# A change to a kernel

A Trainium2 kernel in raw Bass. Each change is traced through the code before it is run; then its result is given, and at the end why.

## The inputs

From the reference program:

~~~python
D_MODEL = 2048
BATCH = 1
SEQ = 256
DEPTH = 1
DEC_BATCH = 8
DEC_SEQ = 8
PAST_LEN = 1024
PAGE_SIZE = 128
HEAD_DIM = 64
ATT_HEADS = (D_MODEL // 2) // HEAD_DIM
ATT_GROUPS = ATT_HEADS // 4
ATT_HPG = ATT_HEADS // ATT_GROUPS
ATT_WIDTH = ATT_HEADS * HEAD_DIM
KV_WIDTH = ATT_GROUPS * HEAD_DIM
N_BRANCH = 3
CMP_BLOCK = 32
CMP_STRIDE = 16
CMP_RATIO = CMP_BLOCK // CMP_STRIDE
CMP_HIDDEN = 256
SEL_BLOCK = 64
N_SEL = 8
WINDOW = 512
Q_BLOCK = 128
HG_KEY = 128
HG_VAL = 128
HG_HEADS = (D_MODEL // 2) // HG_VAL
HG_WIDTH = HG_HEADS * HG_VAL
HG_CHUNK = 64
MIX_WIDTH = ATT_WIDTH + HG_WIDTH
D_FF = 256 * ((8 * D_MODEL // 3 + 255) // 256)
N_BUCKETS = 32
MAX_DISTANCE = 1024
EPS = 1e-6
IN_SPLITS = (ATT_WIDTH, 2 * N_BRANCH * KV_WIDTH, N_BRANCH * ATT_HEADS,
             HG_HEADS * HG_KEY, HG_HEADS * HG_KEY, HG_WIDTH, HG_WIDTH)
D_IN = sum(IN_SPLITS)
kernel_name = 'nsa_hgrn2_macaron_decode_step'
~~~

The reference program's inputs, by name, type and shape:

~~~text
x_prompt: float32 [1, 256, 2048]
x_sample: float32 [8, 8, 2048]
cache_cmp_kv: float32 [1, 80, 128, 2, 4, 64]
cache_slc_kv: float32 [1, 80, 128, 2, 4, 64]
state_win_kv: float32 [1, 8, 512, 2, 4, 64]
state_hgrn: float32 [1, 8, 8, 128, 128]
page_table: int32 [8, 8]
rel_bias_table: float32 [32, 16]
hgrn_lower_bound: float32 [2, 1024]
norm_ffn1: float32 [1, 2048]
w_ffn1_gate_up: float32 [1, 2048, 11264]
w_ffn1_down: float32 [1, 5632, 2048]
norm_mix: float32 [1, 2048]
w_in: float32 [1, 2048, 6704]
q_norm: float32 [1, 4, 4, 64]
k_norm: float32 [1, 3, 4, 64]
w_cmp1: float32 [1, 2, 2, 1024, 256]
b_cmp1: float32 [1, 2, 256]
w_cmp2: float32 [1, 2, 256, 64]
b_cmp2: float32 [1, 2, 64]
attn_out_norm: float32 [1, 1024]
hgrn_out_norm: float32 [1, 8, 128]
w_out: float32 [1, 2048, 2048]
norm_ffn2: float32 [1, 2048]
w_ffn2_gate_up: float32 [1, 2048, 11264]
w_ffn2_down: float32 [1, 5632, 2048]
~~~

## The kernel

This version passes the check below. Parts that the changes do not touch are left out, as marked.

~~~python
from contextlib import ExitStack
import numpy as np
import concourse.bass as bass
from concourse import mybir
F32 = mybir.dt.float32
F32R = mybir.dt.float32r
I32 = mybir.dt.int32
ALU = mybir.AluOpType
ACT = mybir.ActivationFunctionType
AX = mybir.AxisListType
P = 128
D = 2048
KT = D // P
TP, NB, TS = 256, 8, 8
T = TP + NB * TS
# ... lines 16 to 25 left out
HG = 8
# ... lines 27 to 60 left out
def build(nc, io, scr):
    ctx = ExitStack()
    with ctx:
        BASE = 16512
        KB = 1024
        def at(name, off, shape, dt=F32):
            n = 4
            for d in shape[1:]:
                n *= d
            assert off * KB + n <= 207.8 * KB, (name, off, n)
            return nc.alloc_sbuf_tensor_at(name, shape, dt, offset=BASE + -(-int(off * KB) // 32) * 32)
# ... lines 72 to 175 left out
        knb = at("knb", 105.25, [P, 2, 80])
        psm = at("psm", 105.875, [P, 80])
        pcn = at("pcn", 106.1875, [P, 64])
        pg = at("pg", 106.4375, [64, P])
        st_s = [at(f"st_s{k}", 106.9375 + 0.1875 * k, [P, 40]) for k in range(2)]
        scr17 = at("scr17", 107.3125, [P, 2, 17])
        k_win = at("k_win", 14.125, [P, 4, 256])
        k_sel = at("k_sel", 188.125, [P, NPG, 256])
        s_v = at("s_v", 18.125, [P, 12, 256])
        pts = at("pts", 30.125, [P, 12 * P])
        vnb = at("vnb", 186.4375, [80, 256])
        pts_b = at("pts_b", 187.4375, [P, P])
        hk = at("hk", 188.125, [P, HG, T])
        seg = at("seg", 198.125, [P, T])
        ebl = at("ebl", 199.375, [P, HG, NB])
        ebc = at("ebc", 199.625, [P, 4, HG])
        st = at("st", 201.125, [P, HG, P])
        ors = at("ors", 205.125, [P, T])
# ... lines 194 to 201 stand in the diff
        dq_ = at("dq", 180.125, [P, 2, HG, 64])
        qi_ = at("qi", 184.125, [P, 2, HG, 64])
        osq_h = at("osq_h", 188.125, [P, 2, T])
        ort_h = at("ort_h", 190.625, [P, 2, T])
        ors_h = at("ors_h", 193.125, [P, 2, T])
        s0 = [at(f"s0_{k}", off, [P, NB, P]) for k, off in enumerate((116.125, 120.125, 132.125, 136.125))]
        oraw = at("oraw", 76.125, [P, 4, D // 2])
        ohi = at("ohi", 108.125, [P, 2, D // 2], F32R)
        olo = at("olo", 124.125, [P, 2, D // 2], F32R)
        block = ctx.enter_context(nc.Block())
        X = lambda a: a.rearrange("p a b -> p (a b)")
        gu = lambda f, g: dict(kind="gu", f=f, g=g, n=2 * FG, body=4, size=D, m=P)
        dn = lambda f, g: dict(kind="dn", f=f, g=g, n=2 * KT, body=8, size=HALF * P, m=P)
        phases = [ph(0, g) for g in range(GROUPS) for ph in (gu, dn)]
        phases += [dict(kind="in", n=N_IN, body=1, size=KT * 48, last=True)]
        phases += [ph(1, g) for g in range(GROUPS) for ph in (gu, dn)]
        n = ev = pairs = 0
        for k, ph in enumerate(phases):
# ... lines 220 to 473 left out
        def first_layer(v, half):
            return (w1raw[:, 4 * half:4 * half + 4].rearrange("p j r e -> p (j r e)"),
                    io["w_first"][v, :, 2048 * half:2048 * half + 2048])
        def sync_cached(sp):
# ... lines 478 to 488 left out
            for u in range(UNITS_C):
# ... lines 490 to 493 left out
                if u == 2:
                    for half in range(2):
                        sp.wait_ge(s["w1_lo"], 8)
                        sp.dma_start(*first_layer(1, half)).then_inc(s[f"w1_ld{half}"], 16)
# ... lines 498 to 638 left out
        def in_matmuls(pe, a, half):
            g, m = IN0 + a, in_width(a)
            if half == 0:
# ... lines 642 to 646 left out
            for k in range(KT // 2 * half, KT // 2 * half + KT // 2):
# ... lines 648 to 653 left out
            if half:
# ... lines 655 to 733 left out
        def half_slot(a, half):
            return 2 * (a - A_H) + half
        def pe_in(pe):
            pe.sem_inc(s["s_pv"], 1)
            pe.sem_inc(s["s_sc"], 1)
            for a in range(N_IN):
# ... lines 740 to 745 left out
                    tr.then_inc(s["g_tr"], 1)
                if a in SUM_AT:
                    pe_sums(pe, SUM_AT[a])
                if a in ROW_AT:
                    pe_rows(pe, ROW_AT[a])
                if 8 <= a < 10:
                    pe_compress(pe, 0, a - 8)
                if a == 10:
                    pe.wait_ge(s["nrt"], 2)
                    pe_compress_second(pe, 8, 0, hcp, w2p, 16)
                if 10 <= a < 12:
                    pe_compress(pe, 1, a - 10)
                if a == 11:
                    pe_compress_norm(pe, 4, 16, kq_p)
                if a == 13:
                    pe.wait_ge(s["c_rs"], 5)
                    pe_compress_second(pe, 9, 1, hcp, w2p, 16)
                for half in range(2):
# ... lines 764 to 769 stand in the diff
            for a in range(N_IN):
                if a + 1 < N_IN:
                    in_hi(act, a + 1)
                if a == 1:
                    act_norm(act, 1)
                    act.wait_ge(s["ev"], evicted(0))
                    act.activation(gsig[:, 0:TP], graw[:, 0:TP], ACT.Sigmoid).then_inc(s["g_sig"], 1)
                    act.activation(gsig[:, TP:T].rearrange("q (t b) -> q b t", b=NB),
                                   graw[:, TP:T].rearrange("q (b t) -> q b t", b=NB), ACT.Sigmoid
                                   ).then_inc(s["g_sig"], 1)
                if a == 3:
                    act.wait_ge(s["g_tr"], 1)
                    act.wait_ge(s["x_out"], 64)
                    act.activation(X(gates_p[:, :, :]), bank[7][:, 0:96], ACT.Copy).then_inc(s["g_p"], 1)
                if a in SUM_AT:
                    act_root(act, SUM_AT[a])
                if a + 1 in SUM_AT:
                    act_square(act, SUM_AT[a + 1])
                if a in ROW_AT and ROW_AT[a] % 2 == 0:
                    act_rows(act, ROW_AT[a])
                if a == 9:
                    act_compress(act, 0, 0)
                    act_compress(act, 0, 1)
                if a == 10:
                    act_compress_square(act, 4, 16, kq_p)
                if a == 11:
                    act_compress(act, 1, 0)
                    act_compress(act, 1, 1)
                    act_compress_root(act, 4, 16, kq_p)
                if a == 22:
                    act_bound(act)
                for half in range(2):
                    act_att(act, half_slot(a, half))
                    act_sample(act, half_slot(a, half))
# ... lines 804 to 809 stand in the diff
        def dve_bound(dve, link):
            link(dve.tensor_tensor(lb_t[:, 0, :], lowb[:, 0, :], lowb[:, 1, :], ALU.max))
            link(dve.tensor_tensor(lb_t[:, 1, :], lowb[:, 0, :], lb_t[:, 0, :], ALU.subtract))
            dve.tensor_tensor(lb_t[:, 2, :], lowb[:, 1, :], lb_t[:, 0, :], ALU.subtract).then_inc(s["h_l1"], 1)
        def dve_bound_share(dve, link):
            dve.wait_ge(s["h_l2"], 1)
            link(dve.tensor_tensor(lb_t[:, 3, :], lb_t[:, 1, :], lb_t[:, 2, :], ALU.add))
            link(dve.reciprocal(lb_t[:, 3, :], lb_t[:, 3, :]))
            link(dve.tensor_tensor(lb_t[:, 4, :], lb_t[:, 1, :], lb_t[:, 3, :], ALU.mult))
            dve.tensor_scalar(lb_t[:, 5, :], lb_t[:, 4, :], -1.0, 1.0, ALU.mult, ALU.add).then_inc(s["h_l1"], 1)
        def dve_in(dve, link):
            dve.sem_inc(s["s_add"], 1)
            dve.sem_inc(s["s_o"], 1)
            for a in range(N_IN + 1):
                if a == 1:
                    link(dve.tensor_scalar(gain_q8[:, :], gain_q[:, :], HD ** -0.5, None, ALU.mult))
                    dve_norm(dve, 1)
                if a:
# ... lines 828 to 832 left out
                if a in ROW_AT and ROW_AT[a] % 2:
                    dve_rows(dve, ROW_AT[a])
                if a == 10:
                    dve_compress_bias(dve, 8, 16, kq_p)
                if a == 12:
                    dve_compress_scale(dve, 4, 16, lambda g2: kcp[:, g2, :], kq_p)
                if a == 13:
                    dve_compress_values(dve, 9, 16, 0)
                if a == 14:
                    dve_bound(dve, link)
                if a == 24:
                    dve_bound_share(dve, link)
                for half in range(2):
                    for idx in turned_values(half_slot(a, half))[1:2]:
                        dve_values_turned(dve, idx)
                    if half_slot(a, half) == GATES + 4:
                        dve_gates(dve, link, GATES + 4)
                    dve_att(dve, link, half_slot(a, half))
# ... lines 851 to 856 stand in the diff
            for v in range(2):
                pool.memset(chp_[v][:, :, 64:66], 0.0).then_inc(s["chp_set"], 1)
            for v in range(2):
                pool.wait_ge(s["ev"], evicted(A_CMP + 2 * v + 1))
                for g in range(G):
                    rows = cmpx[64 * (g % 2):64 * (g % 2) + 64, 2 * v + g // 2, 0:TP].rearrange(
                        "p (c j o) -> p j c o", j=8, o=2)
                    for odd in range(2):
                        pool.wait_ge(s["chp_set"], 2 + 8 * v + 2 * g + odd)
                        pool.tensor_copy(chp_[v][64 * odd:64 * odd + 64, :, 16 * g:16 * g + 16], rows[:, :, :, odd]
                                         ).then_inc(s["chp_set"], 1)
                if v == 0:
                    pool.wait_ge(s["g_sig"], 2)
                    pool.dma_start(scr["gates"], gsig[:, TP:T]).then_inc(s["gs_ld"], 16)
                    pool.wait_ge(s["gs_ld"], 16)
                    for k, br in enumerate((1, 2, 0)):
                        pool.dma_start(gates_s[:, k, :], scr["gates"].rearrange("(r h) (t b) -> r (h t) b", r=3, b=NB)[br]
                                       ).then_inc(s["gs_ld"], 16)
# ... lines 875 to 895 left out
        def sync_in(sp):
            for a in range(N_IN):
                g, size = IN0 + a, KT * in_width(a)
                sp.wait_ge(s["lo_ready"], g + (1 if a < 2 else 3))
                sp.dma_start(wraw[:, a % 2, 0:size], io["w_mix"][a - 1] if a else io["w_gate"]).then_inc(s[f"raw{g % RAW}"], 16)
                if a == 5:
                    sp.wait_ge(s["ev"], EV0)
                    for v in range(2):
                        sp.dma_start(w1p[:, v, :, :, :], io["w_cmp1"][0, v].rearrange("r (j p) e -> p r j e", p=P)
                                     ).then_inc(s["w1p_ld"], 16)
                    sp.wait_ge(s["x_out"], 64)
                    sp.dma_start(w2p[:, :, :, :].rearrange("p v t d -> p (v t) d"),
                                 io["w_cmp2"][0].rearrange("v (t p) d -> p (v t) d", p=P)).then_inc(s["w1p_ld"], 16)
                if a == 19:
                    sp.wait_ge(s["c_2"], 10)
                    sp.wait_ge(s["b_out"], 16)
                    sync_bias(sp, 0)
                    for i in range(2):
# ... lines 914 to 921 stand in the diff
                    sync_sample_bias(sp)
# ... lines 923 to 939 stand in the diff
        def bias_ap(offset, ap):
            return bass.AP(tensor=bias_t.tensor, offset=offset, ap=ap)
        def state_in(sp, h):
            if h >= SLOTS:
                sp.wait_ge(s[f"sn_out{h % SLOTS}"], 16 * (h // SLOTS))
            sp.dma_start(s0[h % SLOTS][:, :, :], io["state_hgrn"][0, :, h].rearrange("b d e -> d b e")
                         ).then_inc(s[f"s0_ld{h % SLOTS}"], 16)
        def wait_state(eng, h):
            eng.wait_ge(s[f"s0_ld{h % SLOTS}"], 16 * (h // SLOTS + 1))
        def state_out(sp, h):
# ... lines 950 to 956 stand in the diff
            return (i + 2) % 4
        def out_load(sp, i):
            if i < 4:
                sp.wait_ge(s["lo_ready"], IN0 + N_IN + 3 + i // 2)
            else:
                sp.wait_ge(s["o_lo"], i - 3)
            sp.dma_start(oraw[:, out_buffer(i), :], io["w_mix_out"][i]).then_inc(s[f"o_raw{i % 4}"], 16)
        def mix_sync(sp):
            for i in range(2):
                out_load(sp, i)
            sp.wait_ge(s["s_o"], 4 * NB + 1)
            sp.dma_start(xt[:, :, :], scr["x"]).then_inc(s["xt_ld"], 16)
            for i in range(2, 4):
                out_load(sp, i)
            sp.wait_ge(s["tile_done"], IN0 + N_IN + 2)
            for h in range(SLOTS):
                state_in(sp, h)
            for b in range(BEATS):
                if b == 9:
                    sp.wait_ge(s["h_st"], 4)
                    sp.dma_start(io["o_hgrn_prompt"][0, 0].rearrange("h d e -> d h e"), st[:, :, :]).then_inc(s["y_out"], 16)
                if b >= 11 and b - 11 < HG:
                    state_out(sp, b - 11)
                if b >= 12 and SLOTS <= b - 12 + SLOTS < HG:
# ... lines 981 to 995 stand in the diff
        ev_parity = lambda n, p: (n + 1 - p) // 2
        def att_steps(hs):
            return [(n, hs - START[n]) for n in range(8) if 0 <= hs - START[n] <= values_step(n)]
        def exp_step(n):
            return 2 + UNITS[n][0]
        def turned(n, step):
            k = 2 * (step - exp_step(n) - 2)
            return range(k, min(k + 2, 2 * UNITS[n][0] + 3)) if k >= 0 else range(0)
        def values_step(n):
            return 6 + 2 * UNITS[n][0]
        def buf(a, n):
            return a[:, (n + 1) % 2] if a is sc_ else a[:, n % 2]
        def pe_att_scores(pe, n, p0):
            i, g = UNITS[n]
            nk = P * (i + 1)
            r = slice(64 * (g % 2), 64 * (g % 2) + 64)
            t0 = i * P
            for p in (p0, p0 + 1):
# ... lines 1014 to 1053 left out
        def pe_att(pe, hs):
            for n, step in att_steps(hs):
# ... lines 1056 to 1076 left out
        def act_att(act, hs):
            for n, step in att_steps(hs):
# ... lines 1079 to 1130 left out
            v = sc[:, :, :].rearrange("p h (b k) -> p (h b) k", b=2)[:, :, 0:nk]
            link(dve.tensor_tensor(v, v, stat[:, 48:56].unsqueeze(2).to_broadcast([P, 8, nk]), ALU.mult))
            dve.tensor_tensor(scc[:, :, :], scc[:, :, :], stat[:, 56:60].unsqueeze(2).to_broadcast([P, 4, 16]),
                              ALU.mult).then_inc(s["a_p"], 1)
        def dve_att(dve, link, hs):
            for n, step in att_steps(hs):
                i, g = UNITS[n]
                if (n, step) == (0, 0):
                    dve.wait_ge(s["cpb_ld"], 32)
                    dve.wait_ge(s["g_p"], 1)
                if step == values_step(n):
                    dve.wait_ge(s["a_pv"], n + 1)
                    dve.tensor_copy(q2[64 * (g % 2):64 * (g % 2) + 64, g // 2, :, i * P:(i + 1) * P],
                                    bank[7][0:64, :].rearrange("p (h q) -> p h q", h=4)).then_inc(s["a_o"], 1)
                for k in turned(n, step):
                    if (grp0[n] + k) % 2:
                        evict_att(dve, n, k, dve.tensor_copy)
                if step == exp_step(n) + 1:
# ... lines 1149 to 1155 stand in the diff
            it, piece = sample_piece(hs)
            def scores(o, keys):
                for g2 in range(2):
                    mm = pe.matmul(o[64 * g2:64 * g2 + 64, :], qb[:, g2, :], keys[:, :, g2 * P:(g2 + 1) * P],
                                   start=True, stop=True)
                return mm
            def first(b):
                if b == 0:
                    pe.wait_ge(s["a_add"], 32)
                    pe.wait_ge(s["a_cadd"], 8)
                pe.wait_ge(s["s_st"], 4 * b + 4)
                pe.wait_ge(s["s_kw"], 32 * b + 32)
                pe.wait_ge(s["s_add"], 5 * b + 1)
                for g2 in range(2):
                    mm = pe.matmul(bank[2][64 * g2:64 * g2 + 64, 0:80], qb[:, g2, :], knb[:, g2, :], start=True, stop=True)
                mm.then_inc(s["s_sc5"], 1)
                scores(bank[3], k_win).then_inc(s["s_scw"], 1)
            def group_sums(b):
# ... lines 1174 to 1194 left out
            def values(b):
# ... lines 1196 to 1198 left out
                pe.wait_ge(s["s_o"], 4 * b + 1)
# ... lines 1200 to 1224 left out
        def act_sample(act, hs):
            it, piece = sample_piece(hs)
# ... lines 1227 to 1285 left out
        def sync_values(sp, b):
            sp.wait_ge(s["s_pv"], b + 1)
            if b == 0:
                sp.wait_ge(s["a_pv"], 8)
            for k in range(NPG):
                sp.dma_start(s_v[:, k, :], slc_v[bass.ds(page_of(sp, b, k), 1)].rearrange("n p e -> (n p) e")
                             ).then_inc(s["s_vld"], 16)
            sp.dma_start(s_v[:, NPG:12, :], io["win_v"][b]).then_inc(s["s_vld"], 16)
            for br, src in ((0, io["o_slc_sample"][0, b, :, 1]), (1, io["o_win_sample"][0, b, 512 - TS:512, 1])):
                sp.dma_start(vnb[TS * br:TS * br + TS, :], src.rearrange("t g d -> t (g d)")).then_inc(s["s_vld"], 16)
            sp.dma_start(vnb[16:80, :], scr["vcs"][:, b, :]).then_inc(s["s_vld"], 16)
        def dve_sample(dve, link, hs):
            it, piece = sample_piece(hs)
# ... lines 1299 to 1353 left out
                link(dve.tensor_tensor(st[:, 11:12], st[:, 8:9], gates_s[:, 0, b:b + 1], ALU.mult))
                link(dve.tensor_scalar(psm[:, 0:8], sb[:, 1024:1032], st[:, 11:12], None, ALU.mult))
                dve.tensor_scalar(sb[:, 0:1024], sb[:, 0:1024], st[:, 11:12], None, ALU.mult).then_inc(s["s_p"], 1)
            def turned(b, r):
                dve.wait_ge(s["s_ptr"], 4 * b + r + 1)
                if r == 1:
                    if b == 0:
                        dve.wait_ge(s["a_pv"], 8)
                    dve.wait_ge(s["s_pv"], b + 1)
                    dve.tensor_copy(pts[:, 512:1024], bank[6][:, :]).then_inc(s["s_evd"], 1)
                else:
                    dve.tensor_copy(pts_b[0:80, :], bank[6][0:80, 0:P]).then_inc(s["s_evd"], 1)
            def outputs(b):
                dve.wait_ge(s["s_pv"], b + 2)
                t0 = TP + TS * b
                for par in range(2):
                    r = slice(64 * par, 64 * par + 64)
                    for g2 in range(2):
# ... lines 1372 to 1378 stand in the diff
                link(dve.tensor_copy(bb[:, 1032:1552], bbr[:, 1551:1031:-1]))
                link(dve.tensor_copy(bb[:, 1552:1616], bbr[:, 1552:1616]))
                link(dve.memset(scr17[:, 0, :], HEADS / G + 1.0))
            if piece == 0:
                if it < NB:
                    compressed(it)
                if it:
                    scaled(it - 1)
                if it < NB:
                    shares(it)
            if piece == 1:
                if it < NB:
                    in_window(it)
                if it:
                    turned(it - 1, 1)
                if it < NB:
                    grouped(it)
            if piece == 2:
                if it:
                    turned(it - 1, 3)
                if it < NB:
                    selected(it)
            if piece == 3 and it:
                outputs(it - 1)
        CH, SUB = 64, 16
        NC = TP // CH
        zk = proj[:, T_HF:T_HF + HG, :]
        hb = zk
        flat = lambda a: a.rearrange("p a b -> p (a b)")
        by_seq = lambda a: a.rearrange("p h (b t) -> p h b t", t=TS)
        chunk = lambda c: slice(CH * c, CH * (c + 1))
        def keys_of(c, k):
            if c == NC:
                return dk_[:, c % 2, 0:HG * CH].rearrange("p (h j) -> p h j", h=HG)
            n0, n1 = HG * SUB * k * (k + 1) // 2, HG * SUB * (k + 1) * (k + 2) // 2
            return dk_[:, c % 2, n0:n1].rearrange("p (h j) -> p h j", h=HG)
        def part(c, k):
# ... lines 1416 to 1422 stand in the diff
                act.wait_ge(s["s_st"], 4 * NB)
                act.wait_ge(s["h_l1"], 2)
                act.activation(flat(hk[:, :, :]), flat(zk), ACT.Sigmoid, scale=-1.0).then_inc(s["h_sg"], 1)
                act.wait_ge(s["h_sg"], 1)
                act.activation(flat(zk), flat(zk), ACT.Sigmoid).then_inc(s["h_sg"], 1)
            if hs in (GATES + 2, GATES + 3):
                act.wait_ge(s["h_sg"], 2)
                for h in range(4 * (hs - GATES - 2), 4 * (hs - GATES - 1)):
                    act.activation(proj[:, T_HF + h, :], proj[:, T_HF + h, :], ACT.Ln, scale=lb_t[:, 5, h:h + 1],
                                   bias=lb_t[:, 4, h:h + 1]).then_inc(s["h_ln"], 1)
        def pool_gates(pool):
            pool.wait_ge(s["s_sc"], NB + 1)
            pool.memset(seg[:, :], 1.0).then_inc(s["seg_set"], 1)
            pool.wait_ge(s["seg_set"], 1)
            pool.memset(seg[:, 0:TP:CH], 0.0).then_inc(s["seg_set"], 1)
            pool.memset(seg[:, TP:T:TS], 0.0).then_inc(s["seg_set"], 1)
        def dve_gates(dve, link, hs):
            if hs == GATES + 2:
# ... lines 1441 to 1443 left out
            if hs in (GATES + 3, GATES + 4):
                dve.wait_ge(s["seg_set"], 3)
                for h in range(4 * (hs - GATES - 3), 4 * (hs - GATES - 2)):
                    dve.wait_ge(s["h_ln"], h + 1)
                    dve.tensor_tensor_scan(hb[:, h, :], seg[:, :], hb[:, h, :], 0.0, ALU.mult, ALU.add
                                           ).then_inc(s["h_cum"], 1)
        def turned_values(hs):
            return range(2 * (hs - GATES), 2 * (hs - GATES) + 2) if GATES <= hs < GATES + 3 else ()
        def pe_values_turned(pe, hs):
            for idx in turned_values(hs):
# ... lines 1454 to 1461 left out
                                      proj[:, T_HI + 4 * quad + q, t0:t0 + nt], ident[:, :])
                tr.then_inc(s["hv_tr"], 1)
        def act_values_turned(act, idx):
            i, quad = idx // 2, idx % 2
            nt = TOK[i][1]
            act.wait_ge(s["hv_tr"], idx + 1)
            if idx == 0:
                act.wait_ge(s["s_add"], 5 * NB + 1)
                act.wait_ge(s["s_ptr"], 4 * (NB - 1))
            act.activation(vt[0:nt, i, quad * 512:(quad + 1) * 512], bank[2 + idx % 2][0:nt, :], ACT.Copy
                           ).then_inc(s["hv_eva"], 1)
        def dve_values_turned(dve, idx):
            i, quad = idx // 2, idx % 2
            nt = TOK[i][1]
            dve.wait_ge(s["hv_tr"], idx + 1)
            if idx == 1:
                dve.wait_ge(s["s_ptr"], 4 * (NB - 1))
            dve.tensor_copy(vt[0:nt, i, quad * 512:(quad + 1) * 512], bank[2 + idx % 2][0:nt, :]).then_inc(s["hv_evd"], 1)
# ... lines 1480 to 1485 stand in the diff
                act.activation(osq[:, x % 2, :], mixed(x), ACT.Square).then_inc(s["o_sq"], 1)
            act.wait_ge(s["o_ss"], 8)
            act.activation(ort[:, :], bank[7][:, 0:T], ACT.Sqrt, scale=1.0 / 1024, bias=eps_c[:, 0:1]
                           ).then_inc(s["o_rt"], 1)
        def pe_att_sums(pe):
            for x in range(8):
                pe.wait_ge(s["o_sq"], x + 1)
                pe.matmul(bank[7][:, 0:T], ones[:, :], osq[:, x % 2, :], start=x == 0, stop=x == 7
                          ).then_inc(s["o_ss"], 1)
        def dve_att_scale(dve):
            dve.wait_ge(s["o_rt"], 1)
            dve.reciprocal(ors[:, :], ort[:, :]).then_inc(s["o_rs"], 1)
            dve.wait_ge(s["o_rs"], 1)
            for x in range(8):
                dve.scalar_tensor_tensor(out=mixed(x), in0=mixed(x), scalar=gain_att[:, x:x + 1],
                                         in1=ors[:, :], op0=ALU.mult, op1=ALU.mult).then_inc(s["o_ap"], 1)
        def act_mixed_hi(act, x):
            act.wait_ge(s["o_ap"], x + 1)
# ... lines 1504 to 1507 left out
        def act_out(act, i):
            act.wait_ge(s[f"o_raw{i % 4}"], 16 * (i // 4 + 1))
            if i >= 2:
                act.wait_ge(s["o_done"], i - 1)
            else:
                act.wait_ge(s["tile_done"], IN0 + N_IN + 2)
            act.activation(ohi[:, i % 2, :], oraw[:, out_buffer(i), :], ACT.Copy).then_inc(s["o_hi"], 1)
        def dve_out(dve, i):
            dve.wait_ge(s["o_hi"], i + 1)
            dve.tensor_tensor(olo[:, i % 2, :], oraw[:, out_buffer(i), :], ohi[:, i % 2, :].bitcast(F32), ALU.subtract
                              ).then_inc(s["o_lo"], 1)
        def dve_out_evict(dve, i):
            m = i % KT
            dve.wait_ge(s["o_done"], i + 1)
            if i == 0:
                dve.wait_ge(s["xt_ld"], 16)
            dve.tensor_tensor(xt[:, m, :], xt[:, m, :], bank[i % 2][:, 0:T], ALU.add).then_inc(s["o_ev"], 1)
        def pe_out(pe, i):
            pe.wait_ge(s["o_lo"], i + 1)
            if i >= 2:
                pe.wait_ge(s["o_ev"], i - 1)
            for k in range(8):
                x = 8 * (i // KT) + k
                if i % KT == 0:
                    pe.wait_ge(s["x_lo"], x + 1)
                c = slice(k * P, (k + 1) * P)
                pe.matmul(bank[i % 2][:, 0:T], ohi[:, i % 2, c], xh[:, x, :], start=k == 0, stop=False)
                pe.matmul(bank[i % 2][:, 0:T], ohi[:, i % 2, c], xl[:, x, :], start=False, stop=False)
                mm = pe.matmul(bank[i % 2][:, 0:T], olo[:, i % 2, c], xh[:, x, :], start=False, stop=k == 7)
            mm.then_inc(s["o_done"], 1)
# ... lines 1538 to 1555 left out
        def pe_hgrn_results(pe, c):
            half = 64 * (c % 2)
            r, i = slice(half, half + 64), c // 2
# ... lines 1559 to 1563 left out
            for h in range(HG):
                o = bank[5][:, h * 64:(h + 1) * 64]
                mm = pe.matmul(o, vt[r, i, h * P:(h + 1) * P], am[r, h, :], start=True, stop=c == 0)
# ... lines 1567 to 1575 left out
        def act_decays(act, c):
            for k in range(parts(c)):
                act.wait_ge(s["h_sub"], 5 * c + k + 1)
                for a in (dq_[:, c % 2, :, part(c, k)], keys_of(c, k)):
                    act.activation(a, a, ACT.Exp).then_inc(s["h_exp"], 1)
            act.wait_ge(s["h_sub"], 5 * c + parts(c) + 1)
            act.activation(ks_[:, c % 2], ks_[:, c % 2], ACT.Exp).then_inc(s["h_exp2"], 1)
        def act_carried(act, c):
            if c >= 2:
                act.wait_ge(s["h_op"], c - 1)
            act.activation(qi_[:, c % 2], hb[:, :, chunk(c)], ACT.Exp).then_inc(s["h_exp2"], 1)
            if c < NC:
                act.activation(ebc[:, c, :], hb[:, :, CH * c + CH - 1], ACT.Exp).then_inc(s["h_ebc"], 1)
            else:
                act.activation(ebl[:, :, :], hb[:, :, TP + TS - 1:T:TS], ACT.Exp).then_inc(s["h_ebc"], 1)
        def act_keys(act, c):
            half = 64 * (c % 2) if c < NC else 0
# ... lines 1593 to 1595 left out
            for k in range(2):
                act.activation(kst[half:half + 64, 512 * k:512 * (k + 1)], bank[3 + k][0:64, :], ACT.Copy
# ... lines 1598 to 1604 left out
                last = hb[:, :, CH * c + CH - 1].unsqueeze(2).to_broadcast([P, HG, CH])
                for k in range(CH // SUB):
                    q, nk = part(c, k), SUB * (k + 1)
                    mid = hb[:, :, CH * c + SUB * k + SUB // 2 - 1].unsqueeze(2)
                    dve.tensor_tensor(dq_[:, c % 2, :, q], hb[:, :, CH * c + q.start:CH * c + q.stop],
                                      mid.to_broadcast([P, HG, SUB]), ALU.subtract)
                    dve.tensor_tensor(keys_of(c, k), mid.to_broadcast([P, HG, nk]), hb[:, :, CH * c:CH * c + nk],
                                      ALU.subtract).then_inc(s["h_sub"], 1)
                dve.tensor_tensor(ks_[:, c % 2], last, hb[:, :, tk], ALU.subtract).then_inc(s["h_sub"], 1)
            else:
                mid = hb[:, :, TP + TS // 2 - 1:T:TS].unsqueeze(3).to_broadcast([P, HG, NB, TS])
                last = hb[:, :, TP + TS - 1:T:TS].unsqueeze(3).to_broadcast([P, HG, NB, TS])
                dve.tensor_tensor(by_seq(dq_[:, c % 2]), by_seq(hb[:, :, tk]), mid, ALU.subtract)
                dve.tensor_tensor(by_seq(keys_of(c, 0)), mid, by_seq(hb[:, :, tk]), ALU.subtract).then_inc(s["h_sub"], 1)
                dve.tensor_tensor(by_seq(ks_[:, c % 2]), last, by_seq(hb[:, :, tk]), ALU.subtract).then_inc(s["h_sub"], 1)
        def dve_decayed(dve, link, c):
            for k in range(parts(c)):
                q, d = part(c, k), keys_of(c, k)
                x = slice(CH * c + q.start, CH * c + q.stop)
# ... lines 1624 to 1630 stand in the diff
        def dve_masked(dve, c):
            bk = bank[2][:, :].rearrange("p (h t) -> p h t", h=HG)
            half = 64 * (c % 2)
            if c >= 2:
                dve.wait_ge(s["h_op"], c - 1)
            if c < NC:
                dve.wait_ge(s["h_a"], 4 * c + 4)
                for k in range(CH // SUB):
                    nk, q = SUB * (k + 1), part(c, k)
                    dve.tensor_tensor(am[half:half + nk, :, q], bk[0:nk, :, q],
                                      caus[0:nk, q].unsqueeze(1).to_broadcast([nk, HG, SUB]), ALU.mult
                                      ).then_inc(s["h_am"], 1)
            else:
                dve.wait_ge(s["h_a"], 17)
                dve.tensor_tensor(am[0:64, :, :], bk[0:64, :, :], mask_s[:, :].unsqueeze(1).to_broadcast([64, HG, 64]),
                                  ALU.mult).then_inc(s["h_am"], 1)
        def dve_results(dve, link, c):
            dve.wait_ge(s["h_op"], c + 1)
            dve.tensor_copy(proj[:, T_HI:T_HI + HG, chunk(c)], bank[5][:, :].rearrange("p (h t) -> p h t", h=HG)
# ... lines 1650 to 1665 left out
        def pe_head(pe, h):
# ... lines 1667 to 1674 left out
            pe.matmul(o, vt[0:64, 2, h * P:(h + 1) * P], am[0:64, h, :], start=True, stop=False, skip_group_check=True)
# ... lines 1676 to 1688 left out
        def dve_head(dve, link, h):
# ... lines 1690 to 1697 left out
            for k in range(2):
                half = slot[:, 4 * k:4 * k + 4, :]
                dve.tensor_tensor(half, half, bank[6 + k][:, :].rearrange("p (b e) -> p b e", e=P), ALU.add
# ... lines 1701 to 1716 left out
            pe.wait_ge(s["o_sq"], 8 + h + 1)
            if h >= 2:
                pe.wait_ge(s["o_rt"], 1 + h - 1)
            pe.matmul(bank[3 + h % 2][:, 0:T], ones[:, :], osq_h[:, h % 2, :], start=True, stop=True).then_inc(s["o_ss"], 1)
        def act_head_root(act, h):
            act.wait_ge(s["o_ss"], 8 + h + 1)
            if h >= 2:
                act.wait_ge(s["o_rs"], 1 + h - 1)
            act.activation(ort_h[:, h % 2, :], bank[3 + h % 2][:, 0:T], ACT.Sqrt, scale=1.0 / P, bias=eps_c[:, 0:1]
                           ).then_inc(s["o_rt"], 1)
        def dve_head_scale(dve, link, h):
            dve.wait_ge(s["o_rt"], 1 + h + 1)
            dve.reciprocal(ors_h[:, h % 2, :], ort_h[:, h % 2, :]).then_inc(s["o_rs"], 1)
            dve.wait_ge(s["o_rs"], 1 + h + 1)
            o = mixed(8 + h)
            link(dve.scalar_tensor_tensor(out=o, in0=o, scalar=gain_hg[:, h:h + 1], in1=ors_h[:, h % 2, :],
                                          op0=ALU.mult, op1=ALU.mult))
            dve.tensor_tensor(o, o, proj[:, T_HG + h, :], ALU.mult).then_inc(s["o_ap"], 1)
# ... lines 1735 to 1744 stand in the diff
                        pe_hgrn_scores(pe, b // 2)
                    elif b // 2 < NC:
                        pe_hgrn_results(pe, b // 2)
                elif b - 10 < HG:
                    pe_head(pe, b - 10)
                if b >= 12:
                    pe_head_sum(pe, b - 12)
                if b in OUT_AT:
                    pe_out(pe, OUT_AT[b])
            for i in range(KT, N_OUT):
                pe_out(pe, i)
# ... lines 1756 to 1768 stand in the diff
                if b < 2 * (NC + 1):
                    if b % 2 == 0:
                        if b // 2 < NC:
                            act_decays(act, b // 2 + 1)
                        act_keys(act, b // 2)
                    elif b // 2 < NC:
                        act_carried(act, b // 2 + 1)
                    else:
                        act.activation(flat(proj[:, T_HG:T_HG + HG, :]), flat(proj[:, T_HG:T_HG + HG, :]), ACT.Silu)
                if 0 <= b - 11 < HG:
                    act_head_square(act, b - 11)
                if 0 <= b - 12 < HG:
                    act_head_root(act, b - 12)
                if 0 <= b - 13 < HG:
                    act_mixed_hi(act, 8 + b - 13)
            for i in range(KT, N_OUT):
                if i + 1 < N_OUT:
                    act_out(act, i + 1)
                if i > KT:
                    act_next_x(act, i - KT - 1)
        def act_next_x(act, m):
            act.wait_ge(s["o_ev"], KT + m + 1)
            act_split_x(act, 2, m)
            act.wait_ge(s["nsum"], 2 * KT + m + 1)
            act.activation(sq2[:, m % 4, :], xt[:, m, :], ACT.Square).then_inc(s["nsq"], 1)
# ... lines 1794 to 1805 stand in the diff
                        dve_decays(dve, b // 2 + 1)
                    else:
# ... lines 1808 to 1815 stand in the diff
                        dve_masked(dve, b // 2)
                    elif b // 2 < NC:
                        dve_results(dve, link, b // 2)
                if 0 <= b - 10 < HG:
                    dve_head(dve, link, b - 10)
                if 0 <= b - 12 < HG:
                    dve_head_scale(dve, link, b - 12)
            for i in range(KT, N_OUT):
                dve_out_evict(dve, i - 1)
                if i + 1 < N_OUT:
                    dve_out(dve, i + 1)
                if i >= KT + 2:
                    dve_split_x(dve, 2, i - KT - 2)
            dve_out_evict(dve, N_OUT - 1)
            for m in (KT - 2, KT - 1):
                dve_split_x(dve, 2, m)
        def mix_pool(pool):
            pool_in(pool)
# ... lines 1834 to 1866 left out
        def _(act):
            act.dma_start(onehot[:, :], io["c_onehot"]).then_inc(s["ld_table"], 16)
            act.dma_start(table[0:32, :], io["rel_bias_table"]).then_inc(s["ld_table"], 16)
            for half in range(2):
                act.dma_start(*first_layer(0, half)).then_inc(s[f"w1_ld{half}"], 16)
# ... lines 1872 to 2054 left out
~~~

## The check

Each version is built for the chip and then run in the instruction-level simulator with its race detector on. The run must end, and the outputs must be finite and agree with the reference within bounds. A version can fail by a data race, a semaphore race, a deadlock, NaN or inf, wrong values, a read of memory that it has not written, or a refusal by the build. The simulator fills memory that was never written with NaN and refuses most reads of bytes that still belong to an earlier tile.

## Change 1, to the kernel above

~~~diff
--- before.py
+++ after.py
@@ -194,8 +194,8 @@
         am = at("am", 14.125, [P, HG, 64])
         dk_ = at("dk", 46.125, [P, 2, HG * 160])
         ks_ = at("ks", 66.125, [P, 2, HG, 64])
-        osq = at("osq", 70.125, [P, 2, T])
-        ort = at("ort", 72.625, [P, T])
+        osq = at("osq", 104.125, [P, 2, T])
+        ort = at("ort", 106.625, [P, T])
         vt = at("vt", 92.125, [P, 3, HG * P])
         kst = at("kst", 104.125, [P, HG * P])
         vm_ = at("vm", 140.125, [64, 2, NB, P])
@@ -764,6 +764,8 @@
                     pe_att(pe, half_slot(a, half))
                     pe_sample(pe, half_slot(a, half))
                     pe_values_turned(pe, half_slot(a, half))
+                    if half_slot(a, half) == GATES + 6:
+                        pe_att_sums(pe)
                     in_matmuls(pe, a, half)
             pe_sample(pe, half_slot(N_IN, 0))
         def act_in(act):
@@ -804,6 +806,10 @@
                     for idx in turned_values(half_slot(a, half))[0:1]:
                         act_values_turned(act, idx)
                     act_gates(act, half_slot(a, half))
+                    if half_slot(a, half) == GATES + 5:
+                        act_att_squares(act)
+                        act.wait_ge(s["h_cum"], HG)
+                        act_carried(act, 0)
         def act_bound(act):
             act.wait_ge(s["h_l1"], 1)
             act.activation(flat(lb_t[:, 1:3, :]), flat(lb_t[:, 1:3, :]), ACT.Exp).then_inc(s["h_l2"], 1)
@@ -851,6 +857,9 @@
                     dve_sample(dve, link, half_slot(a, half))
                     if half_slot(a, half) < GATES + 4:
                         dve_gates(dve, link, half_slot(a, half))
+                    if half_slot(a, half) == GATES + 6:
+                        link(dve.memset(am[:, :, :], 0.0))
+                        dve_att_scale(dve)
         def pool_in(pool):
             pool.wait_ge(s["x_out"], 64)
             pool.wait_ge(s["c_out"], 32)
@@ -914,8 +923,8 @@
                         sp.dma_start(cpb[:, i, :, :], bias_ap(C_CP + i * P * 16, [[16, P], [C_ALL, HEADS], [1, 16]])
                                      ).then_inc(s["cpb_ld"], 16)
                     sync_bias(sp, 1)
-                if a in (26, 30):
-                    k = (a - 26) // 4
+                if a in (24, 28):
+                    k = (a - 24) // 4
                     sp.wait_ge(s["a_add"], 8 * k + 8)
                     sync_bias(sp, 2 + k)
                 if a == 27:
@@ -923,17 +932,16 @@
                 if a == 33:
                     sp.wait_ge(s["a_add"], 24)
                     sync_window_keys(sp, 0)
-                if a == 37:
+                if a == 35:
                     sp.wait_ge(s["a_tr"], grp0[7])
                     sync_keys(sp, 0)
-                if a >= 39 and a % 2:
-                    b = (a - 37) // 2
+                if 37 <= a < 51 and a % 2:
+                    b = (a - 35) // 2
                     sp.wait_ge(s["s_sc"], b + 1)
                     sync_window_keys(sp, b)
                     sync_keys(sp, b)
-                if a >= 40 and a % 2 == 0:
-                    sync_values(sp, (a - 40) // 2)
-            sync_values(sp, NB - 1)
+                if a >= 38 and a % 2 == 0:
+                    sync_values(sp, (a - 38) // 2)
         def sync_bias(sp, g):
             sp.dma_start(tb_[:, g % 2], bias_ap(4 * g * C_ALL, [[1, P], [C_ALL, 4], [1, 256]])).then_inc(s[f"tb_ld{g % 2}"], 16)
         bias_t = scr["bias"]
@@ -950,7 +958,7 @@
             sp.wait_ge(s["h_sn"], 2 * (h + 1))
             sp.dma_start(io["o_hgrn_sample"][0, :, h].rearrange("b d e -> d b e"), s0[h % SLOTS][:, :, :]
                          ).then_inc(s[f"sn_out{h % SLOTS}"], 16)
-        OUT_AT = {**{b: b for b in range(11)}, 12: 11, 14: 12, 17: 13, 18: 14, 19: 15}
+        OUT_AT = {**{b: b + 1 for b in range(11)}, 13: 12, 17: 13, 18: 14, 19: 15}
         BEAT_OF = {i: b for b, i in OUT_AT.items()}
         BEATS = 20
         def out_buffer(i):
@@ -981,15 +989,16 @@
                     state_in(sp, b - 12 + SLOTS)
                 if b in OUT_AT and OUT_AT[b] + 5 < N_OUT:
                     i = OUT_AT[b]
-                    if i == 0:
+                    if b == 0:
                         out_load(sp, 4)
+                        out_load(sp, 5)
                     out_load(sp, i + 5)
             for i in range(21, N_OUT):
                 out_load(sp, i)
             for k in range(SLOTS):
                 sp.wait_ge(s[f"sn_out{k}"], 16 * (HG // SLOTS))
         UNITS = [(i, g) for g in range(G) for i in range(2)]
-        START = [8 * (n // 2) + 3 * (n % 2) - 2 for n in range(8)]
+        START = [7 * (n // 2) + 3 * (n % 2) - 2 for n in range(8)]
         grp0 = [0]
         for i, g in UNITS:
             grp0.append(grp0[-1] + 2 * (i + 1) + 1)
@@ -1149,7 +1158,7 @@
                     dve_att_probs(dve, link, n)
                 if step < 2:
                     dve_att_scores(dve, link, n, 2 * step)
-        S0 = 29
+        S0 = 26
         def sample_piece(hs):
             return divmod(hs - S0, 4) if 0 <= hs - S0 < 4 * (NB + 1) else (0, 4)
         def pe_sample(pe, hs):
@@ -1372,7 +1381,7 @@
                         c0 = 64 * g2 + 32 * par
                         dve.tensor_copy(q2[r, g2, :, t0:t0 + TS], bank[7][r, c0:c0 + 32].rearrange("p (h t) -> p h t", t=TS)
                                         ).then_inc(s["s_o"], 1)
-            if hs == S0 - 9:
+            if hs == S0 - 6:
                 dve.wait_ge(s["bb_ld"], 16 * 3 * HEADS)
                 dve.wait_ge(s["gs_ld"], 64)
                 link(dve.tensor_copy(bb[:, 0:1032], bbr[:, 1031::-1]))
@@ -1416,7 +1425,7 @@
             return slice(0, CH) if c == NC else slice(SUB * k, SUB * (k + 1))
         def parts(c):
             return 1 if c == NC else CH // SUB
-        GATES = 60
+        GATES = S0 + 31
         def act_gates(act, hs):
             if hs == GATES + 1:
                 act.wait_ge(s["s_sc"], NB + 1)
@@ -1480,6 +1489,7 @@
         def mixed(x):
             return q2[:, x // 4, x % 4, :] if x < 8 else proj[:, T_HI + x - 8, :]
         def act_att_squares(act):
+            act.wait_ge(s["s_o"], 4 * NB + 1)
             for x in range(8):
                 if x >= 2:
                     act.wait_ge(s["o_ss"], x - 1)
@@ -1624,7 +1634,7 @@
                 dve.wait_ge(s["h_exp"], 2 * (4 * c + k) + 2)
                 link(dve.tensor_tensor(dq_[:, c % 2, :, q], dq_[:, c % 2, :, q], proj[:, T_HQ:T_HQ + HG, x], ALU.mult))
                 dve.tensor_tensor(d, d, hk[:, :, CH * c:CH * c + d.shape[2]], ALU.mult).then_inc(s["h_mul2"], 1)
-            dve.wait_ge(s["h_exp2"], 2 * c + 1)
+            dve.wait_ge(s["h_exp2"], 2 * c + 1 if c else 2)
             dve.tensor_tensor(ks_[:, c % 2], ks_[:, c % 2], hk[:, :, chunk(c)], ALU.mult).then_inc(s["h_ks"], 1)
             dve.wait_ge(s["h_exp2"], 2 * c + 2)
             link(dve.tensor_tensor(qi_[:, c % 2], qi_[:, c % 2], proj[:, T_HQ:T_HQ + HG, chunk(c)], ALU.mult))
@@ -1735,10 +1745,9 @@
         def mix_pe(pe):
             pe_in(pe)
             pe.wait_ge(s["ev"], EV_IN)
-            pe.wait_ge(s["s_o"], 4 * NB + 1)
-            pe_att_sums(pe)
             pe.wait_ge(s["hv_eva"], 3)
             pe.wait_ge(s["hv_evd"], 3)
+            pe_out(pe, 0)
             for b in range(BEATS):
                 if b < 2 * (NC + 1):
                     if b % 2 == 0:
@@ -1756,13 +1765,10 @@
         def mix_act(act):
             act_in(act)
             act_out(act, 0)
-            act.wait_ge(s["s_o"], 4 * NB + 1)
-            act_att_squares(act)
-            act.wait_ge(s["h_cum"], HG)
-            act_decays(act, 0)
-            act_carried(act, 0)
             for x in range(8):
                 act_mixed_hi(act, x)
+            act_decays(act, 0)
+            act_out(act, 1)
             for b in range(BEATS + 1):
                 if b in OUT_AT:
                     act_out(act, OUT_AT[b] + 1)
@@ -1794,12 +1800,11 @@
         def mix_dve(dve):
             link = Chain(dve, s["dve_chain"])
             dve_in(dve, link)
-            link(dve.memset(am[:, :, :], 0.0))
             dve_out(dve, 0)
             dve.wait_ge(s["h_cum"], HG)
             dve_decays(dve, 0)
-            dve_att_scale(dve)
             dve_decayed(dve, link, 0)
+            dve_out(dve, 1)
             for b in range(BEATS):
                 if b < 2 * NC:
                     if b % 2 == 0:
@@ -1808,8 +1813,7 @@
                         dve_decayed(dve, link, b // 2 + 1)
                 if b in OUT_AT:
                     i = OUT_AT[b]
-                    if i:
-                        dve_out_evict(dve, i - 1)
+                    dve_out_evict(dve, i - 1)
                     dve_out(dve, i + 1)
                 if b < 2 * (NC + 1):
                     if b % 2 == 0:
~~~

### Trace

1. The diff in order.
 - `osq` and `ort` move to 104.125 and 106.625.
 - `pe_in` gains `pe_att_sums` at GATES+6.
 - `act_in` gains squares, a wait on `h_cum` and `act_carried(0)` at GATES+5.
 - `dve_in` gains the `am` memset and `dve_att_scale` at GATES+6.
 - The bias, key and value loads in `sync_in` move earlier, and the trailing `sync_values` goes.
 - `OUT_AT` shifts by one, and `mix_sync` adds a load.
 - `START` uses stride 7, S0 becomes 26, the `bb` copy is at S0-6, and GATES is S0+31 = 57.
 - `act_att_squares` gains the `s_o` wait.
 - `dve_decayed` waits for 2 on `h_exp2` when c is 0.
 - The three mix prologues are reordered.

2. Slot numbers. D_IN is 6704. Without the 48 gate columns that is 52 tiles of 128, so N_IN = 53. The split order puts the first HG tile at a = 21, which agrees with the old last piece (29+35 = 64 = half_slot(53,0)). The new last sample piece is 26+35 = 61, at a = 51, half 1. GATES+5 = 62 and GATES+6 = 63 are the halves of a = 52, so every engine's loop reaches them. The trailing `pe_sample` at 64 gives 64-26 = 38, not below 36, and does nothing.

3. Space. `osq` is 2*320*4 = 2560 B, from 104.125 to 106.625; `ort` ends at 107.875. They lie over `knb`, `psm`, `pcn`, `pg`, `st_s` and `scr17`, and under `kst` (104.125 to 108.125). Can a sample still be live? `act.wait_ge(s["s_o"], 4 * NB + 1)` asks for 33, the initial 1 plus 4*8. The last increment follows `outputs(7)`, which waits `s_pv` >= 9, behind the last values. In the other direction, `act_keys(0)` writes `kst` on ACT after `act_mixed_hi`, which waits `o_ap` up to 8; that follows DVE's reciprocal of `ort`, and `o_ss` 8 covers PE's reads of `osq`. Both sides are closed for the printed tenants.

4. Does the hs 62/63 triangle hang? ACT squares x = 0 and 1 freely, then needs `o_ss`. PE runs `in_matmuls(52,0)`, then `pe_att_sums`, which supplies it. The hi part of tile 52 was issued by `in_hi(act, 52)` at a = 51. ACT's Sqrt needs `o_ss` 8; DVE waits `o_rt` at hs 63, and before that it owes PE tile 52's low part, whose lines are left out but which must precede PE's a = 52. Tile 52's eviction is in DVE's a = 53 trip. `h_cum` 8 comes from DVE slots 60 and 61. No cycle appears.

5. Bank 7: the sums start after `o_sq`, so after `s_o` 33, the last DVE read of bank 7. The removed PE wait on `s_o` is carried by that chain. `q2` is scaled only after `o_rt`, behind all the squares.

6. `act_carried(0)` now comes before the last tile is complete and writes `qi_[:, 0]` (184.125 to 186.125) and `ebc`. `vnb` begins at 186.4375, so it is not touched. Other tenants of 184 are in lines left out. `ors` at 205.125 and `am` at 14.125 are also written earlier; `am` overlies `k_win`, whose last reader is behind `s_o`.

7. `h_exp2` for c = 0: carried gives 1, the `ks_` Exp gives 2. Would the old threshold of 1 release `ks_` early? `2 * c + 1 if c else 2` parses as 2 for c = 0. For c >= 1, decays(c) still precedes carried(c), so 2c+1 is the decay.

8. Mix prologue. ACT: out(0), eight mixed_hi, decays(0), out(1). DVE: out(0), decays(0), decayed(0), out(1). ACT's decays wait `h_sub`, which DVE produces after `o_hi` 1. DVE's out(1) needs `o_hi` 2, after ACT's decays. PE's `pe_out(0)` needs `o_lo` 1 and `x_lo` 8; the `x_lo` producer is left out, but its inputs come from `o_ap`, already independent of PE's beats.

9. Beats. `OUT_AT` gives 1..11 at 0..10, then 12 at 13, and 13, 14, 15 at 17 to 19. At b = 0 ACT does out(2) with `o_done` 1 from `pe_out(0)`, DVE evicts 0 and does out(2), PE does out(1). At b = 13 DVE evicts 11 and does out(13). At b = 19 it evicts 14 and does out(16); the tail evicts 15. Each index occurs once. `BEAT_OF` loses key 0; no printed line reads it.

10. Sync loads: b = 0 takes 4, 5 and 6 (waits `o_lo` 1, 2, 3), b = 10 takes 16, b = 13 takes 17 (`o_lo` 14), b = 19 takes 20, and the tail starts at 21. Load 17 needs `dve_out(13)` of beat 13; `state_in(5)` is ahead of it at b = 13, and head 5 is at beat 15. Nothing circular.

11. `sync_in`. Key loads: a = 35, then 37 to 49 for b = 1..7; values: 38 to 52 for b = 0..7, eight in all, so the removed tail is accounted for. a = 24 waits `a_add` 8 (n = 1 step 1, hs 2, a = 22). a = 28 waits 16 (hs 9, a = 25). a = 35 waits `a_tr` 27 (n = 6, hs 24, a = 33). a = 38 waits `a_pv` 8 (hs 30, a = 36). Each wait is met at least two tiles behind raw loads already issued.

12. START is now -2, 1, 5, 8, 12, 15, 19, 22. n = 3 begins at hs 8, where n = 1, whose `sc_` half it shares, is at step 7, turning its last block. Previously DVE met `a_pv` of n = 1 first, at hs 9. Can the new scores overwrite live probabilities? At step 7 k = 4, and `(grp0[n] + k) % 2` is (3+4)%2 = 1, so DVE itself evicts that turned block before n = 3 in the same slot. That copy needs PE's transpose finished, and PE completes in order. n = 5 (11+4, for n = 3) and n = 7 (19+4, for n = 5) are the same. Even units do not overlap: n = 2 ends at 11, n = 4 starts at 12. If another engine writes `scc`, its wait is in omitted lines. Turn order stays 8, then 9, 10, then 13, so counts stay monotonic.

13. The sample-to-attention offset is kept: n = 7 ends at 30 = S0+4, as 33 was 29+4. The `bb` copy stays at hs 20.

14. Weighing: no certain fault was found. The riskiest new access is `osq`/`ort` over the sample scratch and `kst`, closed by the `s_o` wait and the `o_ap` wait. What remains is unseen tenants of 184 and 205, and stride 7's hidden waits; a failure there would be a race. The expectation is a pass.

Verdict before the run: it passes the check (chance of passing: 70 in 100).

### Result

The version passed the check. It also gave the right result on a Trainium2 chip.

## Why change 1 passed

A near version failed with a data race:

~~~text
RaceCondition: Single-core race (core 0)
READ(ks_181) without proper synchronization with prior op WRITE(ks_181) which is Activation instruction #634, but this READ is only synchronized with Activation instructions through #633.
Prior Instruction I-6093 : ACT Activation wait:S[s_h_sub]>=5 out=[dt.float32@ks_181_set:[[1024, 128], [1, 512]]] in=[dt.float32@ks_181_set:[[1024, 128], [1, 512]], 0, 1, 0] func=ActivationFunctionType.Exp  update:S[s_h_exp2]++1
[cut]
~~~

From that version to this one:

~~~diff
--- before.py
+++ after.py
@@ -1635,5 +1635,5 @@
                 link(dve.tensor_tensor(dq_[:, c % 2, :, q], dq_[:, c % 2, :, q], proj[:, T_HQ:T_HQ + HG, x], ALU.mult))
                 dve.tensor_tensor(d, d, hk[:, :, CH * c:CH * c + d.shape[2]], ALU.mult).then_inc(s["h_mul2"], 1)
-            dve.wait_ge(s["h_exp2"], 2 * c + 1)
+            dve.wait_ge(s["h_exp2"], 2 * c + 1 if c else 2)
             dve.tensor_tensor(ks_[:, c % 2], ks_[:, c % 2], hk[:, :, chunk(c)], ALU.mult).then_inc(s["h_ks"], 1)
             dve.wait_ge(s["h_exp2"], 2 * c + 2)
~~~

The easiest place to break is the count on `h_exp2`. ACT now runs `act_carried(act, 0)` inside `act_in` at GATES+5, while `act_decays(act, 0)` stays in `mix_act`, after the eight `act_mixed_hi` calls. For c = 0 the first increment is therefore the `qi_` Exp and the second is the `ks_` Exp. Before the change, decays came first, so the value 1 did mean that `ks_` was done.

The near version kept `dve.wait_ge(s["h_exp2"], 2 * c + 1)`, which is 1 for c = 0, and the early carried Exp already met it. Its message names the ACT write I-6093 of `ks_`, with the wait `s_h_sub` >= 5 (5*0 + 4 + 1) and the update of `s_h_exp2`. The reader is not named; it is likely DVE's multiply of `ks_` by `hk`. Ordering only through #633 fits the earlier `h_exp` wait, 2*3 + 2 = 8, which covers the eight Exps just before it.

`2 * c + 1 if c else 2` makes DVE wait for both. For c >= 1 the beats still issue `act_decays` on an even b and `act_carried` on the odd b after it, so 2c+1 remains the decay. The rule comes from the code and the message: a count does not protect what the engine issues after the increment that reaches it, in the order now issued.

The trace in hindsight. Step 7 decided it: it recounted carried as 1 and the `ks_` Exp as 2, and parsed the conditional correctly, which is the exact line between the two versions. Step 14 named the `osq`/`ort` overlay as the riskiest access; that closes by the `s_o` and `o_ap` waits of step 3.



Steps 4, 6, 8 and 12 leaned in part on left-out lines: the low part of tile 52, other tenants near 184 and 205, the `x_lo` producer, and the other engines' waits on `scc`. The pass settles these doubts for the simulator's race detector on this build; the chip run shows right results only.

To carry over. When a change moves one of two increments of a shared semaphore ahead of the other on an engine, recount which instruction gives each value and check every waiter's threshold, the first trip separately from the loop.
